# A change to a kernel

A Trainium2 kernel in Tile. Each change is traced through the code before it is run; then its result is given, and at the end why.

## The inputs

From the reference program:

~~~python
D_MODEL = 1024
BATCH = 1
SEQ = 256
DEPTH = 2
GRID_W = 64
CTX_LEN = 256
BLOCK = 128
WINDOW = 128
ROPE_THETA = 10000.0
A_HQ = 8
A_HKV = 2
A_HD = 64
B_H = 4
B_HD = 64
B_VD = 2 * B_HD
C_HQ = 8
C_HKV = 2
C_HD = 128
N_EXPERTS = 16
N_GROUPS = 4
EXPERTS_PER_GROUP = N_EXPERTS // N_GROUPS
TOP_K = 2
D_EXPERT = 512
N_EVEN = (DEPTH + 1) // 2
N_ODD = DEPTH // 2
ALPHA = (2 * DEPTH) ** 0.25
BETA = (8 * DEPTH) ** -0.25
LN_EPS = 1e-5
QK_EPS = 1e-6
SUBLN_EPS = 1e-5
EVEN_SPLITS = (A_HQ * A_HD, A_HKV * A_HD, A_HKV * A_HD, B_H * 2 * B_HD, B_H * 2 * B_HD, B_H * B_VD)
EVEN_IN = sum(EVEN_SPLITS)
EVEN_OUT = A_HQ * A_HD + B_H * B_VD
ODD_SPLITS = (C_HQ * C_HD, C_HKV * C_HD, C_HKV * C_HD)
ODD_IN = sum(ODD_SPLITS)
ODD_OUT = C_HQ * C_HD
kernel_name = 'hybrid_diffusion_window_diff_axial_moe'
_drawn_inputs = setup_inputs
def setup_inputs(seed: int = 0) -> dict:
    key = jax.random.key(seed)
    ks = jax.random.split(key, 25)
    def nrm(k, shape, s):
        return jax.random.normal(k, shape, jnp.float32) * s
    return {
        'x': nrm(ks[0], (BATCH, SEQ, D_MODEL), 1.0),
        'c': nrm(ks[1], (BATCH, D_MODEL), 1.0),
        'ctx': nrm(ks[2], (BATCH, CTX_LEN, D_MODEL), 1.0),
        'c_ctx': nrm(ks[3], (D_MODEL,), 1.0),
        'w_mod': nrm(ks[4], (DEPTH, D_MODEL, 6 * D_MODEL), 0.5 * D_MODEL ** -0.5),
        'b_mod': nrm(ks[5], (DEPTH, 6 * D_MODEL), 0.02),
        'ln_g': 1.0 + nrm(ks[6], (DEPTH, 2, D_MODEL), 0.02),
        'ln_b': nrm(ks[7], (DEPTH, 2, D_MODEL), 0.02),
        'w_in_even': nrm(ks[8], (N_EVEN, D_MODEL, EVEN_IN), D_MODEL ** -0.5),
        'w_out_even': nrm(ks[9], (N_EVEN, EVEN_OUT, D_MODEL), BETA * EVEN_OUT ** -0.5),
        'sink_logits': nrm(ks[10], (N_EVEN, A_HQ), 0.5),
        'lam_q1': nrm(ks[11], (N_EVEN, B_HD), 0.1),
        'lam_k1': nrm(ks[12], (N_EVEN, B_HD), 0.1),
        'lam_q2': nrm(ks[13], (N_EVEN, B_HD), 0.1),
        'lam_k2': nrm(ks[14], (N_EVEN, B_HD), 0.1),
        'subln_g': 1.0 + nrm(ks[15], (N_EVEN, B_VD), 0.02),
        'w_in_odd': nrm(ks[16], (N_ODD, D_MODEL, ODD_IN), D_MODEL ** -0.5),
        'w_out_odd': nrm(ks[17], (N_ODD, ODD_OUT, D_MODEL), BETA * ODD_OUT ** -0.5),
        'q_norm_g': 1.0 + nrm(ks[18], (N_ODD, C_HD), 0.02),
        'k_norm_g': 1.0 + nrm(ks[19], (N_ODD, C_HD), 0.02),
        'w_router': nrm(ks[20], (D_MODEL, N_EXPERTS), D_MODEL ** -0.5),
        'b_router': nrm(ks[21], (N_EXPERTS,), 0.01),
        'w_gate': nrm(ks[22], (DEPTH, N_EXPERTS, D_MODEL, D_EXPERT), D_MODEL ** -0.5),
        'w_up': nrm(ks[23], (DEPTH, N_EXPERTS, D_MODEL, D_EXPERT), D_MODEL ** -0.5),
        'w_down': nrm(ks[24], (DEPTH, N_EXPERTS, D_EXPERT, D_MODEL), BETA * D_EXPERT ** -0.5),
    }
def setup_inputs(seed=0):
    import zlib
    import numpy as np
    out = dict(_drawn_inputs(seed))
    spreads = {}
    factors = {'b_mod': 3.574,
     'sink_logits': 200.0,
     'lam_q1': 5.094,
     'lam_k1': 8.0,
     'lam_q2': 8.0,
     'lam_k2': 8.0,
     'subln_g': 27.693,
     'q_norm_g': 76.123,
     'k_norm_g': 79.739,
     'b_router': 3.593}
    for name, (base, spread) in spreads.items():
        noise = np.random.default_rng([zlib.crc32(name.encode()), seed]).standard_normal(out[name].shape)
        drawn = base * np.exp(spread * noise) if base else spread * noise
        out[name] = jnp.asarray(drawn.astype(out[name].dtype))
    for name, factor in factors.items():
        out[name] = (out[name] * factor).astype(out[name].dtype)
    return out
~~~

## The kernel

This version passes the check below. Parts that the changes do not touch are left out, as marked.

~~~python
import math
import numpy as np
import concourse.bass as bass
import concourse.tile as tile
from concourse import mybir
from concourse.masks import make_identity
F32 = mybir.dt.float32
F32R = mybir.dt.float32r
BF = mybir.dt.bfloat16
I32 = mybir.dt.int32
AF = mybir.ActivationFunctionType
ALU = mybir.AluOpType
AX = mybir.AxisListType
PSUM = bass.MemoryType.PSUM
# ... lines 15 to 17 left out
P = 128
D = 1024
NE = 16
ALPHA = 4.0 ** 0.25
LAM0 = 0.2
BIG = 1.0e6
# ... lines 24 to 37 stand in the diff
def cut(cap):
    out, r = [], 0
    while r < cap:
        n = 128 if cap - r >= 128 else (64 if cap - r >= 64 else 32)
        out.append((r, n))
        r += n
    return out
def const_layout():
    parts, off, start = {}, 0, []
    def add(name, a):
        nonlocal off
        a = np.ascontiguousarray(np.asarray(a, np.float32).reshape(P, -1))
        parts[name] = (len(start) - 1, off - start[-1], a)
        off += a.shape[1]
    def rope_tables(nm, hd):
# ... lines 53 to 57 left out
        cr, sr, cc, sc = np.cos(ar), np.sin(ar), np.cos(ac), np.sin(ac)
# ... lines 59 to 72 left out
    add("i4", np.broadcast_to(4.0 - np.arange(4), (P, 4)))
    add("i16", np.broadcast_to(16.0 - np.arange(16), (P, 16)))
    tk = np.zeros((P, 4, 4))
    tk[:, :, 0] = np.arange(P)[:, None]
    tk[:, :, 1] = 128.0 * np.arange(4)[None, :]
    tk[:, :, 3] = 1.0
    add("tok", tk)
    for l in range(2):
        c = CAPS[l]
        add(f"scap{l}", np.broadcast_to(np.array(c["static"]), (P, NE - ndyn(l))))
        add(f"dcap{l}", np.broadcast_to(np.array(c["dyn"] + (0,) * (ndyn(l) - len(c["dyn"]))), (P, ndyn(l))))
        nj, jj = [], []
        p = np.arange(P)
        for r0, R in blocks_of(l):
# ... lines 87 to 101 left out
class K:
# ... lines 103 to 109 left out
    def wdma(self, *pairs):
        for dst, src in pairs:
            i = self.nc.sync.dma_start(dst, src)
            if self.last_w is not None:
                self.tc.add_manual_dep(i.ins, self.last_w, NOSYNC, reason="weight order")
# ... lines 115 to 123 left out
        return pool.tile(shape, F32, name=tag, tag=tag, bufs=n)
    def wload(self, src, K, n):
        kk = 2048 // n
        ts = []
# ... lines 128 to 132 left out
    def psum(self, shape, role="acc", dt=F32):
        tag, bufs = self.pmap[role]
        return self.pp.tile(shape, dt, name=tag, tag=tag, bufs=bufs)
    def phase(self, kind):
        if self.c_pp:
            self.c_pp()
        g = self.tc.tile_pool(name=f"pp{self.npp}", bufs=1, space=PSUM)
        self.npp += 1
        self.pp = g.__enter__()
        self.c_pp = lambda: g.__exit__(None, None, None)
# ... lines 143 to 149 stand in the diff
        if len(shape) == 2:
            v = v.rearrange("p (a b) -> p a b", b=shape[1])
        return v
# ... lines 153 to 156 left out
    def tr(self, out, in_, n=128):
        self.nc.tensor.transpose(out, in_, self.ident[:n, :n])
    def rows(self, dst, col, n):
        nc = self.nc
        ps = self.psum([8 * n, P], "tr")
        self.tr(ps, col.rearrange("p a k -> p (a k)"))
        r = self.wk0.tile([8 * n, P], F32, name="cr", tag="cr", bufs=2)
        nc.vector.tensor_copy(r, ps)
        self.ndr += 1
        d = self.dp.tile([8 * n, P], F32, name=f"rows{self.ndr}")
# ... lines 167 to 176 stand in the diff
        r = self.wk0.tile([n, P], F32, name="cr", tag="cr", bufs=2)
        self.load(r, src_rows)
        ps = self.psum([P, n], "tr")
        self.tr(ps, r, n)
        nc.vector.tensor_copy(dst, ps)
    def load(self, dst, src):
        self.nc.sync.dma_start(dst, src)
    def wload1(self, dst, src):
# ... lines 185 to 204 left out
        ps = self.psum([P, 16], "tr")
# ... lines 206 to 221 left out
        for dst, nm in ((self.lng, "ln_g"), (self.lnb, "ln_b")):
# ... lines 223 to 227 left out
        self.load(self.brow16, bass.AP(tensor=a["b_router"].tensor, offset=0, ap=[[0, P], [1, NE]]))
    def rstd(self, out, var, n, eps):
        t = self.sm.tile([P, n], F32, name="ve", tag="ve")
        self.nc.vector.tensor_scalar(t, var, float(eps), None, op0=ALU.add)
        self.nc.gpsimd.tensor_tensor(out, t, self.nhalf[:, :n], op=ALU.pow)
    def mod_load(self, l, r):
        src = self.a["w_mod"][l].rearrange("(k p) n -> p k n", p=P)
# ... lines 235 to 237 left out
        acc = self.wk0.tile([P, 512], F32, name="macc", tag="macc")
# ... lines 239 to 253 left out
        pt = self.psum([P, 4, P], "m")
# ... lines 255 to 277 left out
        nc.vector.scalar_tensor_tensor(s, sc, 1.0, g, op0=ALU.add, op1=ALU.mult)
        nc.vector.scalar_tensor_tensor(b, sc, 1.0, bb, op0=ALU.add, op1=ALU.mult)
        nc.vector.tensor_add(b, b, sh)
    def split(self, hi, lo, src):
        self.nc.scalar.copy(hi, src)
        self.nc.vector.tensor_sub(lo, src, hi)
    def mm3(self, ps, xh, xl, wh, wl, first, last):
        mm = self.nc.tensor.matmul
        mm(ps, xh, wh, start=first, stop=False)
        mm(ps, xh, wl, start=False, stop=False)
        mm(ps, xl, wh, start=False, stop=last)
# ... lines 289 to 321 left out
        kk = 2
        ts = []
# ... lines 324 to 331 left out
        ps = self.psum([P, n], "acc")
# ... lines 333 to 336 left out
        ps = self.psum([P, n], "acc")
# ... lines 338 to 344 left out
        ov = out.rearrange("p (h d) -> p h d", d=hd)
        zv = z.rearrange("p (h d) -> p h d", d=hd)
        cb = c[:, None, :].to_broadcast([P, nh, hd])
        nc.vector.tensor_tensor(ov, zv, cb, op=ALU.mult)
# ... lines 349 to 356 left out
        src = self.a["w_in_even"][0].rearrange("(k p) n -> p k n", p=P)
# ... lines 358 to 361 left out
        ts = []
# ... lines 363 to 398 left out
        self.load(self.sink, bass.AP(tensor=a["sink_logits"].tensor, offset=0, ap=[[0, P], [1, 8]]))
        self.lq = ap.tile([P, 4, 64], F32, name="lq")
        for i, nm in enumerate(("lam_q1", "lam_k1", "lam_q2", "lam_k2")):
# ... lines 402 to 410 left out
        nc.vector.tensor_copy(self.mk[:, 1], self.const("m1"))
# ... lines 412 to 420 left out
    def attn_a(self, part, g, qk, v, oT):
        nc, wk, sm = self.nc, self.wk, self.sm
        mk = self.mk
        k0, nk = (0, 512) if part == 0 else (256, 256)
        nkt = nk // P
        for i in range(2):
            pr = 2 * g + i
            nsk = self.nsk[:, 2 * pr:2 * pr + 2]
            for tt in range(2):
                t = 2 * part + tt
                pss = []
                st = sm.tile([P, 5, 2], F32, name="st", tag="st")
# ... lines 433 to 453 left out
                PT = []
# ... lines 455 to 469 left out
        nc, wk, sm = self.nc, self.wk, self.sm
        k0, nk = (0, 512) if part == 0 else (256, 256)
        nkt = nk // P
        st = sm.tile([P, 2, 8], F32, name="stb", tag="stb")
# ... lines 474 to 495 left out
            aT = wk.tile([P, nkt, P], F32, name="aT", tag="PT", bufs=4)
# ... lines 497 to 507 left out
        pt = self.psum([P, 2, P], "tr")
# ... lines 509 to 517 left out
        for i, nm in enumerate(("q_norm_g", "k_norm_g")):
# ... lines 519 to 531 left out
    def odd(self, get_h, oT, pre):
        nc, a = self.nc, self.a
        ap, wk, sm = self.ap, self.wk, self.sm
# ... lines 535 to 581 left out
        for h in range(8):
            kv = h // 4
            PT = wk.tile([P, 4, 256], F32, name="PT", tag="big", bufs=2)
# ... lines 585 to 602 left out
    def norm(self, z, act=False):
        nc, sm = self.nc, self.sm
        bs = sm.tile([P, 2, 6], F32, name="bs", tag="bs")
        for h in range(2):
            nc.vector.bn_stats(bs[:, h], z[:, 512 * h:512 * h + 512])
        mv = sm.tile([P, 4], F32, name="mv", tag="mv")
        nc.vector.bn_aggr(mv[:, 0:2], bs)
        self.rstd(mv[:, 2:3], mv[:, 1:2], 1, 1e-5)
        if act:
            nc.vector.scalar_tensor_tensor(mv[:, 3:4], mv[:, 0:1], -1.0, mv[:, 2:3], op0=ALU.mult, op1=ALU.mult)
            nc.scalar.activation(z, z, AF.Identity, scale=mv[:, 2:3], bias=mv[:, 3:4])
        else:
            nc.vector.tensor_scalar(z, z, mv[:, 0:1], mv[:, 2:3], op0=ALU.subtract, op1=ALU.mult)
    def out_load(self, l):
        src = (self.a["w_out_even"], self.a["w_out_odd"])[l][0]
        return self.wload(src.rearrange("(k p) n -> p k n", p=P), 8, D)
    def out_proj(self, l, ts, w, oT, rows, h2d, score):
        nc, wk = self.nc, self.wkb
        for t in ts:
# ... lines 622 to 634 left out
            for hh in range(2):
                pt = self.psum([P, 4, P], "tr")
# ... lines 637 to 647 left out
            sc = score[:, t, :]
            nc.scalar.activation(sc, ps, AF.Exp, scale=-1.0)
            nc.vector.tensor_scalar(sc, sc, 1.0, None, op0=ALU.add)
            nc.vector.reciprocal(sc, sc)
# ... lines 652 to 658 stand in the diff
            self.nc.vector.tensor_copy(G[:, 3 * c], self.mvec(l, c, 2))
            self.affine(G[:, 3 * c + 1], G[:, 3 * c + 2], self.lng[:, 2 * l], self.lnb[:, 2 * l],
                        self.mvec(l, c, 4), self.mvec(l, c, 3))
# ... lines 662 to 673 left out
    def route_a(self, l, T, s, rp):
        nc, sm = self.nc, self.sm
        V = nc.vector
# ... lines 677 to 686 stand in the diff
        sv = sel.rearrange("p t (g i) -> p (t g) i", i=4)
        p6 = t_("p6", G, 6)
        TT(p6[:, :, 0:3], sv[:, :, 0:1].to_broadcast([P, G, 3]), sv[:, :, 1:4], op=ALU.add)
# ... lines 690 to 693 left out
        m1 = t_("m1", T, 1)
# ... lines 695 to 710 left out
        TT(A, o[0], o[1], op=ALU.add)
        Ab = t_("Ab", T, NE, dt=BF)
        V.tensor_copy(Ab, A)
        pr = self.psum([P, T, NE], "ix")
        for t in range(T):
            for u in range(t + 1):
                nc.tensor.matmul(pr[:, t, :], self.onesb if u < t else self.trib, Ab[:, u, :], start=u == 0, stop=u == t)
# ... lines 718 to 747 stand in the diff
        V.tensor_reduce(pos, gt, axis=AX.X, op=ALU.add)
        iota = self.const("iota")
        PM = t_("PM", ND, ND)
        TT(PM, pos[:, None, :].to_broadcast([P, ND, ND]), iota[:, 0:ND][:, :, None].to_broadcast([P, ND, ND]), op=ALU.is_equal)
# ... lines 752 to 805 stand in the diff
            for r0, R in cut(cap):
                dd = self.sp.tile([P, T, P], BF, name="dd", tag="dd")
                nj = P // R
                nc.vector.tensor_tensor(dd.rearrange("p t (j r) -> p t j r", r=R),
                                        iota[:, r0:r0 + R][:, None, None, :].to_broadcast([P, T, nj, R]),
                                        rt["Rs"][:, :, sc:sc + 1][:, :, :, None].to_broadcast([P, T, nj, R]), op=ALU.is_equal)
# ... lines 812 to 819 stand in the diff
        c = self.sm.tile([P, n, 4], F32, name="ixc", tag="ixc", bufs=2)
        nc.vector.tensor_copy(c, pi)
        nc.vector.tensor_add(w[:, 0], c[:, :, 0], c[:, :, 1])
        nc.vector.tensor_scalar(w[:, 1], c[:, :, 3], -8192.0, 8192.0, op0=ALU.mult, op1=ALU.add)
        nc.vector.tensor_add(w[:, 0], w[:, 0], w[:, 1])
        nc.vector.tensor_copy(gi, w[:, 0])
        nc.vector.tensor_add(w[:, 2], w[:, 0], c[:, :, 2])
        if nj is not None:
            nc.vector.tensor_tensor(w[:, 2], w[:, 2], nj, op=ALU.mult)
            nc.vector.tensor_tensor(w[:, 2], w[:, 2], jj, op=ALU.add)
        nc.vector.tensor_copy(si, w[:, 2])
    def expert_load(self, l, kind, i):
# ... lines 832 to 835 left out
        for nm in ("w_gate", "w_up", "w_down"):
            K = 4 if nm == "w_down" else 8
            if kind == "s":
                src = a[nm][l][CAPS[l]["first"] + i].rearrange("(k p) f -> p k f", p=P)
# ... lines 840 to 843 left out
    def gather(self, xg, gi, R, h2d, NT):
        self.nc.gpsimd.indirect_dma_start(out=xg[:R, :], out_offset=None, in_=h2d[:, :], in_offset=IOA(ap=gi[:R, :], axis=0),
                                          bounds_check=NT - 1, oob_is_err=False)
    def scatter(self, y, si, R, yd, NT):
        nj = P // R
        self.nc.gpsimd.indirect_dma_start(out=yd.rearrange("r (j w) -> (r j) w", j=nj), out_offset=IOA(ap=si, axis=0),
                                          in_=y, in_offset=None, bounds_check=2 * NT * nj - 1, oob_is_err=False)
    def xgT(self, xg, R):
        nc = self.nc
        xt = self.ep.tile([P, 8, R], F32, name="xt", tag="xt")
        kb = min(8, 512 // R)
        for k0 in range(0, 8, kb):
            pt = self.psum([P, kb, R], "tr")
            for k in range(kb):
                self.tr(pt[:, k, :], xg[:R, P * (k0 + k):P * (k0 + k) + P], R)
            nc.any.tensor_copy(xt[:, k0:k0 + kb, :], pt)
        return xt
    def hidden(self, xt, R, gate, up):
        nc, ep = self.nc, self.ep
        aT = ep.tile([P, 4, R], F32, name="aT", tag="aT")
# ... lines 864 to 878 left out
        W = 8 * R
        q = 512 // W
        ps = self.psum([P, W])
        for k in range(8):
            for j in range(2 * q):
                src = gate(k) if j < q else up(k)
                jj = j % q
                nc.tensor.matmul(ps[R * j:R * j + R, :], xt[:, k, :], src[:, W * jj:W * jj + W],
                                 start=k == 0, stop=k == 7, tile_position=(0, R * j), skip_group_check=True)
        gu = ep.tile([P, W], F32, name="gu", tag="gu")
        nc.any.tensor_copy(gu, ps)
        n = W // P
        pt = self.psum([P, n, 2, q, R], "tr")
        for i in range(n):
            self.tr(pt[:, i].rearrange("p a b c -> p (a b c)"), gu[:, P * i:P * i + P])
        sg = ep.tile([P, n, q, R], F32, name="sgs", tag="sg")
        nc.scalar.activation(sg, pt[:, :, 0], AF.Sigmoid)
# ... lines 896 to 948 stand in the diff
        rt = self.rt
        ro = self.gp.tile([P, NE, T, T], F32, name=f"ro{l}")
        fl = self.gp.tile([P, NE, T], F32, name=f"fl{l}")
        for b in range(T):
            for t in range(T):
                nc.vector.scalar_tensor_tensor(ro[:, :, b, t], rt["rk"][:, t, :], -128.0 * b, rt["cap"], op0=ALU.add, op1=ALU.subtract)
            nc.vector.tensor_scalar(fl[:, :, b], rt["ov"], -128.0 * b, None, op0=ALU.add)
        fi = self.gp.tile([P, NE, T], I32, name=f"fi{l}")
# ... lines 957 to 963 stand in the diff
        NT = P * T
        v = nc.values_load(self.ovi[0:1, 0:1], min_val=0, max_val=512)
        ro, fi, k2 = prep
        rod, fid, k2d = self.rod[l], self.fid[l], self.k2d[l]
        tok = self.const("tok", 4, 4)
        iota = self.const("iota")
        with tc.If(v > 0):
# ... lines 971 to 973 left out
            with tc.For_i(0, NE, 1) as e, tc.tile_pool(name=f"ov{l}", bufs=2) as vp:
                fl = vp.tile([1, T], I32, name="fl")
                nc.sync.dma_start(fl, fid[bass.ds(e, 1)])
                for b in range(T):
                    fv = nc.values_load(fl[0:1, b:b + 1], min_val=0, max_val=512)
                    with tc.If(fv > 0):
                        rs = vp.tile([P, T, T], F32, name="rs")
# ... lines 981 to 1022 stand in the diff
        for k in range(2):
            self.nc.scalar.dma_start(y[:, k], yd[k * NT + P * t:k * NT + P * t + P, :])
        return y
    def combine(self, t, y, rg2):
        nc = self.nc
        nc.scalar.activation(y[:, 0], y[:, 0], AF.Copy, scale=self.gate[:, t, 0:1])
        nc.vector.scalar_tensor_tensor(y[:, 1], y[:, 1], self.gate[:, t, 1:2], y[:, 0], op0=ALU.mult, op1=ALU.add)
        nc.vector.tensor_mul(y[:, 1], y[:, 1], rg2[:, t // 2])
        nc.vector.tensor_add(self.xs[:, t, :], self.xs[:, t, :], y[:, 1])
        self.norm(self.xs[:, t, :], True)
    def scale_rows(self, T, r, alpha):
# ... lines 1034 to 1041 stand in the diff
            if u < 2:
                self.attn_a(part, u, *unit[u], oT)
            else:
# ... lines 1045 to 1064 left out
    def run(self):
        tc, nc, a = self.tc, self.nc, self.a
        def pool(name, bufs=1, side="left", **kw):
            g = tc.tile_pool(name=name, bufs=bufs, side=side, **kw)
            return g.__enter__(), lambda: g.__exit__(None, None, None)
        self.cp, c_cp = pool("cp")
        self.sm, c_sm = pool("sm", 4)
        self.wk0, c_wk0 = pool("wk0", 1)
        ring, c_ring = pool("ring")
        self.ring_add(ring, RING)
        self.gp, c_gp = pool("gp")
# ... lines 1076 to 1083 stand in the diff
        xsp, c_xs = pool("xs", side="right")
        self.xs = xsp.tile([P, 4, D], F32, name="xs")
        self.setup()
        c_fp = None
        for l in range(2):
            T = 4 if l == 0 else 2
            NT = P * T
            self.score = self.gp.tile([P, T, NE], F32, name=f"score{l}")
# ... lines 1092 to 1109 left out
            if l == 0:
# ... lines 1111 to 1120 left out
                oT = op.tile([P, 8, 512], F32, name="oT", tag="xo")
                w = self.even(h, oT, c_h, right)
                ts = (0, 1, 2, 3)
            else:
                self.phase("attn")
                s1, b1 = self.in_cols(1, False)
# ... lines 1127 to 1133 stand in the diff
                def get_h(t):
                    return self.tile_hT(self.xs[:, t, :], t, s1, b1)
                self.odd(get_h, oT, pre)
# ... lines 1137 to 1142 left out
                ts = (0, 1)
            if l == 0:
                c_wk()
# ... lines 1146 to 1152 stand in the diff
            if c_fp:
                c_fp()
            ring3, c_ring3 = pool(f"ring3{l}") if RING3[l] else (None, lambda: None)
            if RING3[l]:
# ... lines 1157 to 1194 stand in the diff
        c_wk()
        c_fp()
        c_xs()
# ... lines 1198 to 1202 left out
_OUT = (1, 256, 1024)
def build(tc, *args):
    K(tc, dict(zip(_INS + ["cst", "out"], args))).run()
def kernel(**inputs):
# ... lines 1207 to 1210 left out
    for name in _INS + ["cst"]:
        a = CONST if name == "cst" else np.ascontiguousarray(inputs[name])
        arrays[f"in_{name}_dram"] = a
        args.append(nc.dram_tensor(f"in_{name}_dram", a.shape, mybir.dt.from_np(a.dtype), kind="ExternalInput").ap())
    args.append(nc.dram_tensor("out_0_dram", _OUT, F32, kind="ExternalOutput").ap())
# ... lines 1216 to 1219 left out
~~~

## The check

Each version is built for the chip and then run in the instruction-level simulator with its race detector on. The run must end, and the outputs must be finite and agree with the reference within bounds. A version can fail by a data race, a semaphore race, a deadlock, NaN or inf, wrong values, a read of memory that it has not written, or a refusal by the build. The simulator fills memory that was never written with NaN and refuses most reads of bytes that still belong to an earlier tile. Tile gives a tile its slot at its first write; tiles of one tag take their slots in the order in which the code first writes them, while other ready work may be reordered; a deadlock over slots is found when the kernel is built.

## Change 1, to the kernel above

~~~diff
--- before.py
+++ after.py
@@ -24,14 +24,14 @@
 NEG = -1.0e30
 RING = 6
 RING2 = 6
-RING3 = (1, 2)
+RING3 = (1, 0)
 CAPS = (
     {"first": 13, "static": (128, 32, 64),
      "dyn": (256, 160, 160, 128, 96, 64, 64, 32, 32, 32, 32, 32, 32),
      "order": (1, 6, 0, 7, 2, 8, 3, 9, 4, 10, 5, 11, 12)},
-    {"first": 0, "static": (64, 192),
-     "dyn": (128, 96, 64, 64, 32, 32, 32, 32, 32, 32, 32),
-     "order": (0, 4, 1, 5, 2, 6, 3, 7, 8, 9, 10)},
+    {"first": 11, "static": (32, 32, 32),
+     "dyn": (192, 128, 96, 64, 64, 64, 32, 32, 32, 32),
+     "order": (6, 0, 7, 1, 8, 2, 3, 4, 5, 9)},
 )
 def ndyn(l):
     return NE - len(CAPS[l]["static"])
@@ -143,7 +143,8 @@
         if kind == "attn":
             self.pmap = {"s": ("s", 2), "tr": ("tr", 2), "o": ("o", 1), "acc": ("acc", 2), "m": ("m", 1)}
         else:
-            self.pmap = {"acc": ("acc", 4), "tr": ("tr", 3), "ix": ("ix", 1)}
+            self.pmap = {"acc": ("acc", 4), "tr": ("tr", 3), "ix": ("ix", 1)} if kind == "moe0" else \
+                {"acc": ("acc", 3), "tr": ("tr", 2), "ix": ("ix", 1), "c": ("c", 2)}
     def const(self, name, *shape):
         part, o, n = CL[name]
         v = self.cst[part][:, o:o + n]
@@ -167,10 +168,22 @@
         nc.scalar.dma_start(d, r)
         self.load(dst.rearrange("p a d -> p (a d)"),
                   d.rearrange("a b -> (a b)")[None, :].to_broadcast([P, n * D]))
-    def ln_rows(self, l, i, pool, nm, chain=False):
-        r = pool.tile([P, 2, D], F32, name=nm)
+    def rows_cut(self, dst, col):
+        nc = self.nc
+        ps = self.psum([8, P], "tr")
+        self.tr(ps, col.rearrange("p a k -> p (a k)"))
+        r = self.wk0.tile([8, P], F32, name="cr", tag="cr", bufs=2)
+        nc.vector.tensor_copy(r, ps)
+        d = self.dp.tile([1, D], F32, name="rowc")
+        nc.scalar.dma_start(d.rearrange("o (k p) -> (o k) p", p=P), r)
+        for R, v in dst.items():
+            W = D * R // P
+            for j in range(P // R):
+                self.load(v[R * j:R * j + R, :], d[:, W * j:W * j + W].to_broadcast([R, W]))
+    def ln_rows(self, l, i, pool, nm, tags=None):
+        r = [pool.tile([P, D], F32, name=f"{nm}{j}", tag=(tags or (nm + "0", nm + "1"))[j]) for j in range(2)]
         for j, src in enumerate(("ln_g", "ln_b")):
-            (self.wload1 if chain else self.load)(r[:, j], bass.AP(tensor=self.a[src].tensor, offset=(2 * l + i) * D, ap=[[0, P], [1, D]]))
+            (self.wload1 if tags else self.load)(r[j], bass.AP(tensor=self.a[src].tensor, offset=(2 * l + i) * D, ap=[[0, P], [1, D]]))
         return r
     def cols(self, dst, src_rows, n):
         nc = self.nc
@@ -652,7 +665,10 @@
             h2 = wk.tile([P, D], F32, name="h2", tag="h2")
             nc.vector.tensor_mul(h2, self.xs[:, t, :], G2)
             nc.vector.tensor_add(h2, h2, B2)
-            nc.scalar.dma_start(h2d[P * t:P * t + P, :], h2)
+            if l == 0:
+                nc.scalar.dma_start(h2d[P * t:P * t + P, :], h2)
+            else:
+                self.split(self.h2s[0][:, t], self.h2s[1][:, t], h2)
     def mid_rows(self, l, n, pool):
         G = self.wk0.tile([P, 3 * n, 8], F32, name="G", tag="Gc")
         for c in range(n):
@@ -677,10 +693,10 @@
         TT = V.tensor_tensor
         def t_(name, *shape, dt=F32):
             return rp.tile([P] + list(shape), dt, name=name)
-        RH = t_("RH", T, NE, 4, dt=BF)
+        RH = t_("RH", T, NE, 4 + l, dt=BF)
         tok = self.const("tok", 4, 4)
         for t in range(T):
-            V.tensor_copy(RH[:, t], tok[:, t][:, None, :].to_broadcast([P, NE, 4]))
+            V.tensor_copy(RH[:, t, :, 0:4], tok[:, t][:, None, :].to_broadcast([P, NE, 4]))
         sel = t_("sel", T, NE)
         TT(sel, s, self.brow16[:, None, :].to_broadcast([P, T, NE]), op=ALU.add)
         G = 4 * T
@@ -718,30 +734,73 @@
         V.tensor_scalar(A, A, -BIG, BIG, op0=ALU.mult, op1=ALU.add)
         rk = t_("rk", T, NE)
         TT(rk, pr, A, op=ALU.add)
+        NS = NE - ndyn(l)
+        st = CAPS[l]["first"]
+        Rs = t_("Rs", T, NE)
+        V.tensor_copy(Rs[:, :, 0:NS], rk[:, :, st:st + NS])
+        if l == 0:
+            V.tensor_scalar(RH[:, :, 0:NS, 2], o[1][:, :, st:st + NS], float(P * T), None, op0=ALU.mult)
+        self.rt = dict(Rs=Rs, RH=RH, rk=rk, o=o, Ab=Ab, s=s)
+    def pieces(self, dst, src, tmp):
+        V = self.nc.vector
+        V.tensor_copy(dst(0), src)
+        V.tensor_tensor(tmp, src, dst(0), op=ALU.subtract)
+        V.tensor_copy(dst(1), tmp)
+        V.tensor_tensor(tmp, tmp, dst(1), op=ALU.subtract)
+        V.tensor_copy(dst(2), tmp)
+    def gates(self, l, T, rp):
+        V = self.nc.vector
+        TT = V.tensor_tensor
+        o, s = self.rt["o"], self.rt["s"]
+        def t_(name, *shape, dt=F32):
+            return rp.tile([P] + list(shape), dt, name=name)
+        g = t_("g", T, 2)
+        m1 = t_("m1c", T, 1)
+        tmp = t_("tmp", T, NE)
+        for i in range(2):
+            TT(tmp, o[i], s, op=ALU.mult)
+            V.tensor_reduce(g[:, :, i], tmp, axis=AX.X, op=ALU.add)
+        V.tensor_reduce(m1[:, :, 0], g, axis=AX.X, op=ALU.add)
+        V.reciprocal(m1, m1)
+        gate = self.gp.tile([P, T, 2], F32, name=f"gate{l}")
+        TT(gate, g, m1.to_broadcast([P, T, 2]), op=ALU.mult)
+        if l == 0:
+            self.gate = gate
+            return
+        gE = t_("gE", T, NE)
+        TT(gE, o[0], gate[:, :, 0:1].to_broadcast([P, T, NE]), op=ALU.mult)
+        TT(tmp, o[1], gate[:, :, 1:2].to_broadcast([P, T, NE]), op=ALU.mult)
+        TT(gE, gE, tmp, op=ALU.add)
+        self.rt["gE"] = gE
+        NS = NE - ndyn(l)
+        st = CAPS[l]["first"]
+        RH = self.rt["RH"]
+        self.pieces(lambda i: RH[:, :, 0:NS, 2 + i], gE[:, :, st:st + NS], tmp[:, :, 0:NS])
+    def route_b(self, l, T, rp):
+        nc = self.nc
+        V = nc.vector
+        TT = V.tensor_tensor
+        Rs, RH, rk, o, Ab = [self.rt[k] for k in ("Rs", "RH", "rk", "o", "Ab")]
         ND, NS = ndyn(l), NE - ndyn(l)
         st = CAPS[l]["first"]
-        d0 = NS if st == 0 else 0
-        Rs = t_("Rs", T, NE)
-        V.tensor_copy(Rs[:, :, 0:NS], rk[:, :, st:st + NS])
-        V.tensor_scalar(RH[:, :, 0:NS, 2], o[1][:, :, st:st + NS], float(P * T), None, op0=ALU.mult)
-        self.rt = dict(Rs=Rs, RH=RH, rk=rk, o=o, Ab=Ab, s=s)
-    def route_b(self, l, T, rp):
-        nc = self.nc
-        V = nc.vector
-        TT = V.tensor_tensor
-        Rs, RH, rk, o, Ab, s = [self.rt[k] for k in ("Rs", "RH", "rk", "o", "Ab", "s")]
-        ND, NS = ndyn(l), NE - ndyn(l)
-        st = CAPS[l]["first"]
-        d0 = NS if st == 0 else 0
         def t_(name, *shape, dt=F32):
             return rp.tile([P] + list(shape), dt, name=name)
+        def others(name, v):
+            if st == 0:
+                return v[:, :, NS:NE]
+            if st + NS == NE:
+                return v[:, :, 0:st]
+            c = t_(name, v.shape[1], ND)
+            V.tensor_copy(c[:, :, 0:st], v[:, :, 0:st])
+            V.tensor_copy(c[:, :, st:ND], v[:, :, st + NS:NE])
+            return c
         pc = self.psum([P, NE], "ix")
         for t in range(T):
             nc.tensor.matmul(pc, self.onesb, Ab[:, t, :], start=t == 0, stop=t == T - 1)
-        cnt = t_("cnt", NE)
-        V.tensor_copy(cnt, pc)
+        cnt = t_("cnt", 1, NE)
+        V.tensor_copy(cnt[:, 0], pc)
         key = t_("key", ND)
-        V.scalar_tensor_tensor(key, cnt[:, d0:d0 + ND], 16.0, self.const("i16")[:, 0:ND], op0=ALU.mult, op1=ALU.add)
+        V.scalar_tensor_tensor(key, others("cntD", cnt)[:, 0], 16.0, self.const("i16")[:, 0:ND], op0=ALU.mult, op1=ALU.add)
         gt = t_("gt", ND, ND)
         TT(gt, key[:, None, :].to_broadcast([P, ND, ND]), key[:, :, None].to_broadcast([P, ND, ND]), op=ALU.is_gt)
         pos = t_("pos", ND)
@@ -752,54 +811,53 @@
         TT(gt, PM, iota[:, 0:ND][:, None, :].to_broadcast([P, ND, ND]), op=ALU.mult)
         idf = t_("idf", ND)
         V.tensor_reduce(idf, gt, axis=AX.X, op=ALU.add)
+        V.tensor_scalar(key, idf, float(st), float(NS), op0=ALU.is_ge, op1=ALU.mult)
         self.ids = self.gp.tile([P, ND], I32, name=f"ids{l}")
-        V.tensor_scalar(self.ids, idf, float(d0), None, op0=ALU.add)
+        TT(self.ids, idf, key, op=ALU.add)
+        second = others("secD", o[1] if l == 0 else self.rt["gE"])
+        rkD = others("rkD", rk)
         K2 = t_("K2", T, ND)
         big = t_("big", ND, ND)
         for t in range(T):
-            for dst, srcv in ((Rs[:, :, NS:NE], rk), (K2, o[1])):
-                TT(big, PM, srcv[:, t, d0:d0 + ND][:, None, :].to_broadcast([P, ND, ND]), op=ALU.mult)
+            for dst, srcv in ((Rs[:, :, NS:NE], rkD), (K2, second)):
+                TT(big, PM, srcv[:, t][:, None, :].to_broadcast([P, ND, ND]), op=ALU.mult)
                 V.tensor_reduce(dst[:, t], big, axis=AX.X, op=ALU.add)
-        V.tensor_scalar(RH[:, :, NS:NE, 2], K2, float(P * T), None, op0=ALU.mult)
+        if l == 0:
+            V.tensor_scalar(RH[:, :, NS:NE, 2], K2, float(P * T), None, op0=ALU.mult)
+        else:
+            self.pieces(lambda i: RH[:, :, NS:NE, 2 + i], K2, big[:, 0:T, :])
         self.rt.update(PM=PM, cnt=cnt, big=big)
     def route_c(self, l, T, rp):
-        nc = self.nc
-        V = nc.vector
+        V = self.nc.vector
         TT = V.tensor_tensor
         ND, NS = ndyn(l), NE - ndyn(l)
         st = CAPS[l]["first"]
-        d0 = NS if st == 0 else 0
-        rk, o, s, PM, cnt, big = [self.rt[k] for k in ("rk", "o", "s", "PM", "cnt", "big")]
+        PM, cnt, big = [self.rt[k] for k in ("PM", "cnt", "big")]
         def t_(name, *shape, dt=F32):
             return rp.tile([P] + list(shape), dt, name=name)
-        g = t_("g", T, 2)
-        m1 = t_("m1c", T, 1)
-        tmp = t_("tmp", T, NE)
-        for i in range(2):
-            TT(tmp, o[i], s, op=ALU.mult)
-            V.tensor_reduce(g[:, :, i], tmp, axis=AX.X, op=ALU.add)
-        V.tensor_reduce(m1[:, :, 0], g, axis=AX.X, op=ALU.add)
-        V.reciprocal(m1, m1)
-        self.gate = self.gp.tile([P, T, 2], F32, name=f"gate{l}")
-        TT(self.gate, g, m1.to_broadcast([P, T, 2]), op=ALU.mult)
         cap = t_("cap", NE)
+        capD = t_("capD", ND)
         V.tensor_copy(cap[:, st:st + NS], self.const(f"scap{l}"))
         TT(big, PM.rearrange("p s e -> p e s"), self.const(f"dcap{l}")[:, None, :].to_broadcast([P, ND, ND]), op=ALU.mult)
-        V.tensor_reduce(cap[:, d0:d0 + ND], big, axis=AX.X, op=ALU.add)
+        V.tensor_reduce(capD, big, axis=AX.X, op=ALU.add)
+        if st:
+            V.tensor_copy(cap[:, 0:st], capD[:, 0:st])
+        if st < ND:
+            V.tensor_copy(cap[:, st + NS:NE], capD[:, st:ND])
         ov = t_("ov", NE)
-        TT(ov, cnt, cap, op=ALU.subtract)
+        TT(ov, cnt[:, 0], cap, op=ALU.subtract)
         V.tensor_scalar(ov, ov, 0.0, None, op0=ALU.max)
         ovs = t_("ovs", 1)
         V.tensor_reduce(ovs, ov, axis=AX.X, op=ALU.max)
         self.ovi = self.gp.tile([P, 1], I32, name=f"ovi{l}")
         V.tensor_copy(self.ovi, ovs)
         self.rt.update(cap=cap, ov=ov)
-    def block_index(self, l, T, slots, b, gi, si):
+    def block_index(self, l, T, slots, b, ixs):
         nc = self.nc
         iota = self.const("iota")
         rt = self.rt
         n = sum(len(cut(cap)) for _, _, cap in slots)
-        pi = self.psum([P, n, 4], "ix")
+        pi = self.psum([P, n, 4 + l], "ix")
         j = 0
         for kind, i, cap in slots:
             sc = i if kind == "s" else NE - ndyn(l) + i
@@ -812,8 +870,19 @@
                 for t in range(T):
                     nc.tensor.matmul(pi[:, j, :], dd[:, t, :], rt["RH"][:, t, sc, :], start=t == 0, stop=t == T - 1)
                 j += 1
-        self.finish_index(gi[:, b:b + n], si[:, b:b + n], pi, n, self.const(f"nj{l}")[:, b:b + n], self.const(f"jj{l}")[:, b:b + n])
+        x, y = [v[:, b:b + n] for v in ixs]
+        if l == 0:
+            self.finish_index(x, y, pi, n, self.const(f"nj{l}")[:, b:b + n], self.const(f"jj{l}")[:, b:b + n])
+        else:
+            self.finish_gate(x, y, pi, n)
         return b + n
+    def finish_gate(self, tok, gate, pi, n):
+        nc = self.nc
+        c = self.sm.tile([P, n, 5], F32, name="ixc", tag="ixc", bufs=2)
+        nc.vector.tensor_copy(c, pi)
+        nc.vector.tensor_add(tok, c[:, :, 0], c[:, :, 1])
+        nc.vector.tensor_add(gate, c[:, :, 2], c[:, :, 3])
+        nc.vector.tensor_add(gate, gate, c[:, :, 4])
     def finish_index(self, gi, si, pi, n, nj, jj):
         nc = self.nc
         w = self.sm.tile([P, 4, n], F32, name="ix", tag="ix", bufs=2)
@@ -896,53 +965,126 @@
         nc.vector.tensor_mul(sg, sg, pt[:, :, 0])
         nc.vector.tensor_mul(aT.rearrange("p (b i) r -> p i b r", b=q), sg, pt[:, :, 1])
         return aT
-    def down(self, aT, R, w):
+    def down(self, aT, R, w, out):
         nc = self.nc
         nj = P // R
         W = D // nj
-        y = self.ep.tile([P, W], F32, name="y", tag="y")
         if R == 128:
             for n in range(2):
                 ps = self.psum([P, 512])
                 for k in range(4):
                     nc.tensor.matmul(ps, aT[:, k, :], w(k)[:, 512 * n:512 * n + 512], start=k == 0, stop=k == 3)
-                nc.any.tensor_copy(y[:, 512 * n:512 * n + 512], ps)
+                out(ps, slice(512 * n, 512 * n + 512))
         else:
             ps = self.psum([P, W])
             for k in range(4):
                 for j in range(nj):
                     nc.tensor.matmul(ps[R * j:R * j + R, :], aT[:, k, :], w(k)[:, W * j:W * j + W],
                                      start=k == 0, stop=k == 3, tile_position=(0, R * j), skip_group_check=True)
-            nc.any.tensor_copy(y, ps)
-        return y
+            out(ps, slice(0, W))
+    def rows_out(self, R):
+        y = self.ep.tile([P, D * R // P], F32, name="y", tag="y")
+        return y, lambda ps, cs: self.nc.any.tensor_copy(y[:, cs], ps)
+    def pick(self, dd, R, T):
+        nc = self.nc
+        xt = self.ep.tile([P, 8, R], F32, name="xt", tag="xt")
+        kb = min(8, 512 // R)
+        for k0 in range(0, 8, kb):
+            pt = self.psum([P, kb, R], "tr")
+            for k in range(kb):
+                ks = slice(P * (k0 + k), P * (k0 + k) + P)
+                for t in range(T):
+                    for i in range(2):
+                        nc.tensor.matmul(pt[:, k, :], self.h2s[i][:, t, ks], dd[:, t, :R],
+                                         start=t == 0 and i == 0, stop=t == T - 1 and i == 1)
+            nc.any.tensor_copy(xt[:, k0:k0 + kb, :], pt)
+        return xt
+    def put_out(self, R, gate):
+        nc, ep = self.nc, self.ep
+        W = D * R // P
+        yh = ep.tile([P, W], F32R, name="yh", tag="yh")
+        yl = ep.tile([P, W], F32R, name="yl", tag="yl")
+        def out(ps, cs):
+            n = cs.stop - cs.start
+            t = ep.tile([P, n], F32, name="yt", tag="yt")
+            nc.vector.scalar_tensor_tensor(t, ps, gate, self.rg[R][:, cs], op0=ALU.mult, op1=ALU.mult)
+            nc.scalar.copy(yh[:, cs], t)
+            nc.vector.tensor_sub(yl[:, cs], t, yh[:, cs])
+        return (yh, yl), out
+    def put(self, ys, R, tok, T):
+        nc = self.nc
+        W = D * R // P
+        dt = self.sp.tile([P, P * T], F32R, name="dt", tag="dt")
+        nc.vector.tensor_scalar(dt, self.const("iota")[:, 0:P * T], tok, None, op0=ALU.is_equal)
+        for t in range(T):
+            ts = slice(P * t, P * t + P)
+            for n in range(2):
+                ps = self.psum([P, 512], "c")
+                if W >= 512:
+                    parts = [(0 if W == D else R * n, slice(512 * n, 512 * n + 512) if W == D else slice(0, 512), slice(0, 512))]
+                else:
+                    parts = [(R * (2 * n + j), slice(0, W), slice(W * j, W * j + W)) for j in range(2)]
+                for r, src, dst in parts:
+                    for i in range(2):
+                        kw = {} if R == P else dict(tile_position=(r, 0), skip_group_check=True)
+                        nc.tensor.matmul(ps[:, dst], dt[r:r + R, ts], ys[i][r:r + R, src], start=i == 0, stop=i == 1, **kw)
+                x = self.xs[:, t, 512 * n:512 * n + 512]
+                nc.vector.tensor_add(x, x, ps)
     def moe(self, l, T, h2d, yd, rp, later):
+        nc = self.nc
         NT = P * T
         slots = slots_of(l)
         nb = len(blocks_of(l))
-        gi = self.gp.tile([P, nb], I32, name=f"gi{l}")
-        si = self.gp.tile([P, nb], I32, name=f"si{l}")
+        ixs = [self.gp.tile([P, nb], I32 if l == 0 else F32, name=f"ix{i}{l}") for i in range(2)]
         b = [0]
-        def run(part):
+        def onehots(part):
+            out = []
             for kind, i, cap in part:
+                sc = i if kind == "s" else NE - ndyn(l) + i
+                for r0, R in cut(cap):
+                    dd = self.sp.tile([P, T, R], F32R, name="ddr", tag="ddr", bufs=4)
+                    nc.vector.tensor_tensor(dd, self.const("iota")[:, r0:r0 + R][:, None, :].to_broadcast([P, T, R]),
+                                            self.rt["Rs"][:, :, sc:sc + 1].to_broadcast([P, T, R]), op=ALU.is_equal)
+                    out.append(dd)
+            return out
+        def run(part, dds=None):
+            for slot in part:
+                kind, i, cap = slot
                 wg, wu, wd = self.expert_load(l, kind, i)
+                dd = dds or (onehots([slot]) if l else None)
                 for r0, R in cut(cap):
-                    xg = self.xg[b[0] % len(self.xg)]
-                    self.gather(xg, gi[:, b[0]:b[0] + 1], R, h2d, NT)
-                    xt = self.xgT(xg, R)
+                    x, z = [v[:, b[0]:b[0] + 1] for v in ixs]
+                    if l == 0:
+                        xg = self.xg[b[0] % len(self.xg)]
+                        self.gather(xg, x, R, h2d, NT)
+                        xt = self.xgT(xg, R)
+                        y, out = self.rows_out(R)
+                    else:
+                        xt = self.pick(dd.pop(0), R, T)
+                        y, out = self.put_out(R, z)
                     aT = self.hidden(xt, R, wg, wu)
-                    y = self.down(aT, R, wd)
-                    self.scatter(y, si[:, b[0]:b[0] + 1], R, yd, NT)
+                    self.down(aT, R, wd, out)
+                    if l == 0:
+                        self.scatter(y, z, R, yd, NT)
+                    else:
+                        self.put(y, R, x, T)
                     b[0] += 1
         NS = NE - ndyn(l)
         self.route_a(l, T, self.score, rp)
-        n = self.block_index(l, T, slots[:NS], 0, gi, si)
-        run(slots[:NS])
+        dds = onehots(slots[:NS]) if l else None
+        if l:
+            self.gates(l, T, rp)
+            later()
+        n = self.block_index(l, T, slots[:NS], 0, ixs)
+        run(slots[:NS], dds)
         self.route_b(l, T, rp)
         for lo, hi in ((NS, NS + 3), (NS + 3, NS + 8), (NS + 8, len(slots))):
-            n = self.block_index(l, T, slots[lo:hi], n, gi, si)
+            n = self.block_index(l, T, slots[lo:hi], n, ixs)
         run(slots[NS:NS + 2])
+        if not l:
+            self.gates(l, T, rp)
+            later()
         self.route_c(l, T, rp)
-        later()
         run(slots[NS + 2:])
     def overflow_prep(self, l, T):
         nc = self.nc
@@ -957,7 +1099,10 @@
         nc.vector.tensor_scalar(fl, fl, 0.0, None, op0=ALU.max)
         nc.vector.tensor_copy(fi, fl)
         k2 = self.gp.tile([P, NE, T], F32, name=f"k2{l}")
-        nc.vector.tensor_scalar(k2, rt["o"][1].rearrange("p t e -> p e t"), float(P * T), None, op0=ALU.mult)
+        if l == 0:
+            nc.vector.tensor_scalar(k2, rt["o"][1].rearrange("p t e -> p e t"), float(P * T), None, op0=ALU.mult)
+        else:
+            nc.vector.tensor_copy(k2, rt["gE"].rearrange("p t e -> p e t"))
         return ro, fi, k2
     def overflow(self, l, T, h2d, yd, prep):
         tc, nc, a = self.tc, self.nc, self.a
@@ -981,42 +1126,54 @@
                         nc.sync.dma_start(rs.rearrange("p b t -> p (b t)"), rod[bass.ds(e, 1)].rearrange("o p x -> (o p) x"))
                         kk = vp.tile([P, T], F32, name="kk")
                         nc.sync.dma_start(kk, k2d[bass.ds(e, 1)].rearrange("o p t -> (o p) t"))
-                        rh = vp.tile([P, T, 4], BF, name="rh")
-                        nc.vector.tensor_copy(rh, tok[:, 0:T])
-                        nc.vector.tensor_copy(rh[:, :, 2], kk)
+                        rh = vp.tile([P, T, 4 + l], BF, name="rh")
+                        nc.vector.tensor_copy(rh[:, :, 0:4], tok[:, 0:T])
+                        if l == 0:
+                            nc.vector.tensor_copy(rh[:, :, 2], kk)
+                        else:
+                            k3 = vp.tile([P, T], F32, name="k3")
+                            self.pieces(lambda i: rh[:, :, 2 + i], kk, k3)
                         dd = vp.tile([P, T, P], BF, name="dd")
-                        nc.vector.tensor_tensor(dd, iota[:, 0:P][:, None, :].to_broadcast([P, T, P]),
-                                                rs[:, b][:, :, None].to_broadcast([P, T, P]), op=ALU.is_equal)
-                        pi = self.psum([P, 1, 4], "tr")
+                        eq = (iota[:, 0:P][:, None, :].to_broadcast([P, T, P]), rs[:, b][:, :, None].to_broadcast([P, T, P]))
+                        nc.vector.tensor_tensor(dd, *eq, op=ALU.is_equal)
+                        pi = self.psum([P, 1, 4 + l], "ix")
                         for t in range(T):
                             nc.tensor.matmul(pi[:, 0, :], dd[:, t, :], rh[:, t, :], start=t == 0, stop=t == T - 1)
-                        gi = vp.tile([P, 1], I32, name="gi")
-                        si = vp.tile([P, 1], I32, name="si")
-                        self.finish_index(gi, si, pi, 1, None, None)
-                        xg = vp.tile([P, D], F32, name="xg", bufs=1)
-                        nc.vector.memset(xg, 0.0)
-                        self.gather(xg, gi, P, h2d, NT)
-                        xt = self.xgT(xg, P)
+                        ix = [vp.tile([P, 1], F32 if l else I32, name=f"ix{i}") for i in range(2)]
+                        if l == 0:
+                            self.finish_index(*ix, pi, 1, None, None)
+                            xg = vp.tile([P, D], F32, name="xg", bufs=1)
+                            nc.vector.memset(xg, 0.0)
+                            self.gather(xg, ix[0], P, h2d, NT)
+                            xt = self.xgT(xg, P)
+                        else:
+                            self.finish_gate(*ix, pi, 1)
+                            ddr = self.sp.tile([P, T, P], F32R, name="ddr", tag="ddr", bufs=4)
+                            nc.vector.tensor_tensor(ddr, *eq, op=ALU.is_equal)
+                            xt = self.pick(ddr, P, T)
                         def part(nm):
                             kp = 4 if nm == "w_down" else 8
                             n = 4096 // kp
                             s = a[nm][l][bass.ds(e, 1)].rearrange("o (k p) f -> p (o k) f", p=P)
                             def get(k):
-                                w = vp.tile([P, n], F32, name="wv" + nm, tag=f"wv{n}", bufs=2)
+                                w = self.ep.tile([P, n], F32, name="wv" + nm, tag="xt" if kp == 4 else "gu")
                                 nc.sync.dma_start(w, s[:, k, :])
                                 return w
                             return get
                         aT = self.hidden(xt, P, part("w_gate"), part("w_up"))
                         wd = part("w_down")
-                        y = self.ep.tile([P, D], F32, name="y", tag="y")
+                        y, out = self.rows_out(P) if l == 0 else self.put_out(P, ix[1])
                         pss = [self.psum([P, 512]) for _ in range(2)]
                         for k in range(4):
                             w = wd(k)
                             for n in range(2):
                                 nc.tensor.matmul(pss[n], aT[:, k, :], w[:, 512 * n:512 * n + 512], start=k == 0, stop=k == 3)
                         for n in range(2):
-                            nc.vector.tensor_copy(y[:, 512 * n:512 * n + 512], pss[n])
-                        self.scatter(y, si, P, yd, NT)
+                            out(pss[n], slice(512 * n, 512 * n + 512))
+                        if l == 0:
+                            self.scatter(y, ix[1], P, yd, NT)
+                        else:
+                            self.put(y, P, ix[0], T)
     def combine_load(self, t, T, yd):
         NT = P * T
         y = self.wtile([P, 2, D])
@@ -1034,8 +1191,8 @@
         nc = self.nc
         for t in range(T):
             x = self.xs[:, t, :]
-            nc.vector.scalar_tensor_tensor(x, x, alpha, r[:, 0], op0=ALU.mult, op1=ALU.mult)
-            nc.vector.scalar_tensor_tensor(x, r[:, 1], alpha, x, op0=ALU.mult, op1=ALU.add)
+            nc.vector.scalar_tensor_tensor(x, x, alpha, r[0], op0=ALU.mult, op1=ALU.mult)
+            nc.vector.scalar_tensor_tensor(x, r[1], alpha, x, op0=ALU.mult, op1=ALU.add)
     def even(self, h, oT, c_h, right):
         unit = {}
         def attn(u, part):
@@ -1076,8 +1233,8 @@
         self.dp, c_dp = pool("dr", space=DRAM)
         dp = self.dp
         self.phase("attn")
-        self.h2d = [dp.tile([512, D], F32, name="h2d0"), dp.tile([256, D], F32, name="h2d1")]
-        yd = [dp.tile([1024, D], F32, name="yd0"), dp.tile([512, D], F32, name="yd1")]
+        self.h2d = dp.tile([512, D], F32, name="h2d")
+        yd = dp.tile([1024, D], F32, name="yd")
         self.rod = [dp.tile([NE, P, t * t], F32, name=f"rod{t}") for t in (4, 2)]
         self.fid = [dp.tile([NE, t], I32, name=f"fid{t}") for t in (4, 2)]
         self.k2d = [dp.tile([NE, P, t], F32, name=f"k2d{t}") for t in (4, 2)]
@@ -1127,7 +1284,7 @@
                 self.odd_setup()
                 oT = op.tile([P, 8, 256], F32, name="oT", tag="xo")
                 order = (2, 3, 0, 1)
-                ys = {t: self.combine_load(t, 4, yd[0]) for t in order}
+                ys = {t: self.combine_load(t, 4, yd) for t in order}
                 pre += [self.chunk(w_in, c, 512) for c in (0, 512)] + [self.out_load(1)]
                 for t in order:
                     self.combine(t, ys[t], rg2)
@@ -1146,7 +1303,10 @@
                 c_ap()
                 ring2, c_ring2 = pool("ring2")
                 self.ring_add(ring2, RING2, 2)
-            self.out_proj(l, ts, w, oT, self.mid, self.h2d[l], self.score)
+            if l == 1:
+                h2p, c_h2 = pool("h2p")
+                self.h2s = [h2p.tile([P, 2, D], F32R, name=f"h2s{i}") for i in range(2)]
+            self.out_proj(l, ts, w, oT, self.mid, self.h2d, self.score)
             rp, c_rp = pool(f"rp{l}")
             for c in cl:
                 c()
@@ -1157,38 +1317,45 @@
                 self.ring_add(ring3, RING3[l], 7)
             self.fp, c_fp = pool(f"fp{l}", side="right")
             fp = self.fp
-            lp, c_lp = pool(f"lp{l}", side="right")
-            self.phase("moe")
+            self.phase(f"moe{l}")
             self.sp, c_sp = pool(f"sp{l}", 2, side="right")
             self.ep, c_ep = pool(f"ep{l}", 2, side="right")
-            xp, c_xp = pool(f"xp{l}", side="right")
-            self.xg = [xp.tile([P, D], F32, name=f"xg{i}") for i in range(3)]
-            for x in self.xg:
-                nc.gpsimd.memset(x, 0.0)
-            rg2 = fp.tile([P, T // 2, D], F32, name="rg2")
+            if l == 0:
+                xp, c_xp = pool(f"xp{l}", side="right")
+                self.xg = [xp.tile([P, D], F32, name=f"xg{i}") for i in range(3)]
+                for x in self.xg:
+                    nc.gpsimd.memset(x, 0.0)
+                rg2 = fp.tile([P, T // 2, D], F32, name="rg2")
+            else:
+                self.rg = {R: fp.tile([P, D * R // P], F32, name=f"rg{R}") for R in (128, 64, 32)}
             def later():
                 G = self.wk0.tile([P, T // 2, 8], F32, name="G", tag="Gc")
                 for c in range(T // 2):
                     nc.vector.tensor_copy(G[:, c], self.mvec(l, c, 5))
-                self.rows(rg2, G, T // 2)
-                self.scale_rows(T, self.ln_rows(l, 0, lp, "lnB", True), ALPHA)
-            self.moe(l, T, self.h2d[l], yd[l], rp, later)
+                if l == 0:
+                    self.rows(rg2, G, T // 2)
+                else:
+                    self.rows_cut(self.rg, G)
+                r = self.ln_rows(l, 0, self.ep, "lnB", ("xt", "y") if l == 0 else ("yh", "yl"))
+                self.scale_rows(T, r, ALPHA)
+            self.moe(l, T, self.h2d, yd, rp, later)
             self.ring_drop(ring3)
             c_ring3()
             if l == 0:
                 w_in = a["w_in_odd"][0]
                 pre = [self.chunk(w_in, 1024, 512)]
-            c_xp()
+                c_xp()
             prep = self.overflow_prep(l, T)
-            self.overflow(l, T, self.h2d[l], yd[l], prep)
+            self.overflow(l, T, self.h2d, yd, prep)
             c_rp()
+            if l == 1:
+                c_h2()
             c_ep()
             c_sp()
-            c_lp()
         self.wk, c_wk = pool("wkc", 2)
         r = self.ln_rows(1, 1, self.wk, "lnC")
         for t in range(2):
-            self.combine(t, self.combine_load(t, 2, yd[1]), rg2)
+            self.norm(self.xs[:, t, :], True)
         self.scale_rows(2, r, 1.0)
         for t in range(2):
             nc.sync.dma_start(a["out"][0][P * t:P * t + P, :], self.xs[:, t, :])
~~~

### Trace

1. The diff, hunk by hunk.
- `RING3`, `CAPS`: layer 1 loses ring3; static experts become 11..13 with caps (32,32,32), ten dyn caps, `ndyn(1)` = 13.
- `pmap`: layer 1 MoE gets acc 3, tr 2, ix 1, c 2 banks.
- `rows_cut` is new ("tr", "cr", DRAM `rowc`, `rg[R]`); `ln_rows` returns two tagged [P,D] tiles.
- `out_proj`: layer 1 splits `h2` into F32R `h2s[0]`, `h2s[1]`.
- `route_a`: `RH` is 4+l wide. `pieces`, `gates`, `others` are new; `route_b`, `route_c` handle a static range in the middle.
- `block_index`: `pi` is 4+l wide; `finish_gate` is new.
- `down` takes `out`; `pick`, `put_out`, `put` are new (tags xt, yh, yl, yt, dt, ddr; PSUM tr, c).
- `moe`: `onehots`, with `gates` and `later()` moved.
- `overflow_prep`, `overflow`: `gE`, `pi` on "ix", weight tiles moved to `ep` tags xt and gu.
- `scale_rows`, `run`: list indexing, one `h2d` and `yd`, pool `h2p`, `lp` removed, final `norm`.

2. PSUM count. moe0 takes 4+3+1 = 8 banks and moe1 takes 3+2+1+2 = 8. `pick` asks [P,kb,R] with kb·R = 512, 512, 256 for R = 128, 64, 32, so each tile fits a bank.

3. Routing for layer 1, st=11, NS=3, ND=13. `others` copies columns 0:11 and `v[:, :, 14:16]` into 11:13. `key = (idf>=11)*3` maps 11→14 and 12→15. In layer 0, st+NS = 16 gives the view 0:13 and idf ≤ 12 adds nothing. `cap[:, 14:16]` comes from `capD[:, 11:13]`, so all 16 columns are written. `RH` columns 2..4 are written by `gates` for slots 0:3 before the first `block_index`, and by `route_b` for 3:16. Column 4 has a writer before each read.

4. Padding rows. An empty slot row has `dd` = 0, so `pi` = 0, `tok` = 0 and `gate` = 0. `pick` gives a zero column, y is 0, and token 0 receives 0. Can `dt` miss a token? It uses `iota[:, 0:256]`, with tok = p + 128t ≤ 255; the layer 0 cap of 256 already reads `iota` up to 256.

5. Tag "ddr", 4 slots. The static `onehots` makes 3 tiles, each freed by its `pick`. The cap 192 makes 2. No more than 3 are needed at once.

6. `later()` in layer 1. `r` takes one yh and one yl slot, freed by `scale_rows`, which is traced before any `put` adds to `xs`. The loads use `wload1` and precede the first `expert_load`. In layer 0, `r` takes xt and y through the weight chain; the earlier xt and y tiles need only weights earlier in the chain, so a slot frees.

7. `rows_cut`. For R=32, W=256, partitions 32j:32j+32 get columns 256j:256j+256, the layout `down` writes with `w(k)[:, W*j:W*j+W]`. All three `rg` tiles are fully written.

8. `put` for R=128 and R=64. Each `ps` has one part: r=0 with no tile position, or r=64n. Both matmuls of a tile (i=0,1) share one row tile, and n=0 and n=1 take separate "c" tiles. Two live tiles never share a bank, which closes these cases.

9. `put` for R=32. W=256 < 512, so `parts = [(R * (2 * n + j), slice(0, W), slice(W * j, W * j + W)) for j in range(2)]`.
- n=0: r=0 writes `ps[:, 0:256]` at `tile_position=(0,0)`; r=32 writes `ps[:, 256:512]` at `(32,0)`.
- n=1: r=64 and r=96 do the same in the other tile.
- `ps = self.psum([P, 512], "c")` is 2048 bytes per partition, one bank. The lhsT has 128 columns, so both parts write all four quadrants.

Do the written-bits spoil the sum? The second `start=True` comes after the first group has ended, and it clears bits, not data. The values survive.

Are the two parts kept apart in time? They are two row tiles writing one bank and the same quadrants. The Trainium skill, "PSUM — Partial Sum Buffer", states that different row tiles cannot access one bank at the same time, that software must synchronise them, and that such writes raise the collision error. Matmuls start and end in program order, but matmuls on distinct row groups overlap in flight. Tile gives two TensorE instructions queue order only. The columns are disjoint, so no data dependency arises, and the second part reads the same `dt` and `ys` as the first. No printed line puts a wait between the (r=0, i=1) matmul and the (r=32, i=0) matmul. `skip_group_check=True` is no synchronisation. The tiled matmuls of `hidden` and `down` use `tile_position=(0, R*j)`, column tiles on disjoint partitions, which that page allows. This is a bank conflict, and it is reached at the first static slot of layer 1, whose cap is 32.

10. Operand legality. `yh`, `yl`, `dt`, `ddr`, `h2s` are F32R, written by ScalarE or VectorE, and both matmul operands are F32R. The PSUM page notes that float32r matmuls force all column groups. For float32r with a row tile position, the Trainium skill does not say. Row starts 0, 32, 64, 96 match the operands' start partitions. `tensor_add(x, x, ps)` has one PSUM input. `lnB` is an F32 tile under tags yh/yl, loaded without a cast.

11. Overflow slots. `ep` has 2 slots per tag. `wv` for gate and up takes "gu", and `wv` for down takes "xt". With R=128 the branch of `hidden` in lines 864 to 878 runs, and it is left out, so its use of "gu" cannot be checked. For "xt": the input tile is freed when `hidden` ends, and w(0), w(1), w(2), w(3) then rotate, each freed by two matmuls. On acc, `pss` holds 2 of 3 banks. In `finish_gate`, `pi` on "ix" is freed by its copy. Tags of outer pools are written inside the `If` and `For_i` in the passing code by `xgT` and `y` as well, and each new tile is written and read within one trip.

12. Removed blocks. Layer 1 loses the gather, scatter and `combine`. Ordering on `xs` now rests on VectorE tile dependencies: `scale_rows`, the `put` adds, then `norm`. Pool order on the left is h2p, rp opened and `c_rp`, `c_h2` closed; the closures in `cl` are left out. SBUF gains 16 KiB for `h2s` and about 30 KiB of ep and sp tags, and loses xg (12 KiB), lp (8 KiB) and two ring slots. The total cannot be formed.

13. Weighing. A build refusal over space, pool order or float32r row tiling would come first, but no printed line shows one. The conflict of step 9 is in the printed code and occurs at every R=32 block of layer 1 on any input. It would slip by only if the builder inserted a wait across row tiles or the detector ignored such pairs. The forecast is a PSUM bank conflict between the `(0,0)` and `(32,0)` matmuls of `put`.

Verdict before the run: it fails with a data race (chance of passing: 24 in 100).

### Result

The version failed with a data race.

~~~text
PsumBankConflict: PSUM bank conflict (core 0): PE WRITE(c_7148) and the earlier PE WRITE(c_7148) both use PSUM bank 6, partitions 0-31, and nothing orders them: the earlier instruction is PE instruction #3054 and engine PE is only synchronized with PE instructions through #3047. PSUM collision: two Tensor Engine matmuls from different row tiles (stationary operands at SBUF partitions 0 and 32, tiling mode 32x128) write the same PSUM bank quadrant (partitions 0-127 and 0-127) without ordering. The PE array runs different row tiles of one tiling mode concurrently; on trn2 this is NRT error 1004 (PSUM_COLLISION) at 4 or more fp32 columns per matmul and silently wrong sums at 1-2 columns.
Prior Instruction I-7150 :  PE Matmult wait:S[DVE_49]>=1217 out=[dt.float32@c_7148_set:[[512, 128], [1, 256]]] in=[dt.float32r@yl_7081_set:[[256, 32], [1, 256]], dt.float32r@dt_7146_set:[[256, 32], [1, 128]]] start_tensor_calc=False stop_tensor_calc=True tile_size=(32, 128) tile_position=(0, 0) 
Current Instruction I-7151 :  PE Matmult out=[dt.float32@c_7148_set+256:[[512, 128], [1, 256]]] in=[dt.float32r@yh_7080_set+8192:[[256, 32], [1, 256]], dt.float32r@dt_7146_set+8192:[[256, 32], [1, 128]]] start_tensor_calc=True stop_tensor_calc=False tile_size=(32, 128) tile_position=(32, 0) 
~~~

## Trying a fix

Step 9 found this fault: `c_7148` is the `ps` of `put` at R=32. I-7150 is part r=0, i=1 at `tile_position=(0, 0)`; I-7151 is part r=32, i=0 at `(32, 0)`, starting at `+256`. Both use bank 6. Each row tile needs its own "c" tile.

~~~diff
--- before.py
+++ after.py
@@ -1020,5 +1020,4 @@
             ts = slice(P * t, P * t + P)
             for n in range(2):
-                ps = self.psum([P, 512], "c")
                 if W >= 512:
                     parts = [(0 if W == D else R * n, slice(512 * n, 512 * n + 512) if W == D else slice(0, 512), slice(0, 512))]
@@ -1026,9 +1025,10 @@
                     parts = [(R * (2 * n + j), slice(0, W), slice(W * j, W * j + W)) for j in range(2)]
                 for r, src, dst in parts:
+                    ps = self.psum([P, 512], "c")
                     for i in range(2):
                         kw = {} if R == P else dict(tile_position=(r, 0), skip_group_check=True)
                         nc.tensor.matmul(ps[:, dst], dt[r:r + R, ts], ys[i][r:r + R, src], start=i == 0, stop=i == 1, **kw)
-                x = self.xs[:, t, 512 * n:512 * n + 512]
-                nc.vector.tensor_add(x, x, ps)
+                    x = self.xs[:, t, 512 * n + dst.start:512 * n + dst.stop]
+                    nc.vector.tensor_add(x, x, ps[:, dst])
     def moe(self, l, T, h2d, yd, rp, later):
         nc = self.nc
~~~

Each R=32 part now owns one of the two "c" banks. The third part reuses the first bank only after the VectorE add that waited for the first part's matmuls, so row tiles are ordered. The PSUM total stays at 8 banks, and each add reads only the columns written. R=64 and R=128 keep one part per tile. What remains is a later fault, in the `put` of the overflow loop or in float32r accuracy, hidden by this early stop. Chance of passing: 72 in 100.

The patched version passed the check.

The run confirms that the patch cures the fault: row tiles of one `put` no longer share a PSUM tile, and the static and dynamic blocks of layer 1 ran to the end. The overflow loop was built, but its body runs only under `tc.If(v > 0)`, and no printed line shows whether it was entered in layer 1. The patched version was not run on a chip. The cost is that at R=32 each "c" tile holds 256 columns and the adds into `xs` double in number. No other printed place needs mending.

## Why change 1 failed

The rule that decides the case is in the Trainium skill, "PSUM — Partial Sum Buffer": different row tiles may not write one bank together unless software orders them, and disjoint columns do not help. Before the change no printed matmul took a row position. The tiled ones in `hidden` and `down` differ in column tile only.

A chip would likely be harmed (not run): at 256 fp32 columns per matmul the page gives error 1004 when the writes overlap.

The trace in hindsight. Step 9 decided it and holds.

One figure in step 12 is off. "about 30 KiB of ep and sp tags" recounts to 26 KiB: yh 8, yl 8, yt 4, dt 2, ddr 4. The step also omits tag `y`, 8 KiB, which layer 1 no longer allocates.

The runs settle the doubts of steps 10, 12 and 13: the build accepted the space, the pool order and float32r with a row tile position, and the first run showed that no wait was inserted across row tiles. Step 11 rested on the left-out R=128 branch of `hidden`, and step 12 on the left-out closures in `cl`; the patched version passed with both.

To carry over. When a change adds matmuls with a row `tile_position`, list the row position, bank and output quadrants of each pair that nothing but queue order separates. Two different row tiles of one tiling mode that write the same bank and quadrants without ordering can collide even on disjoint columns, so give each its own PSUM tile or put a wait or an explicit drain between them.
